# A change to a kernel

A Trainium2 kernel in raw Bass. Each change is traced through the code before it is run; then its result is given, and at the end why.

## The inputs

From the reference program:

~~~python
D_MODEL = 1024
BATCH = 1
SEQ = 128
DEPTH = 1
DEC_BATCH = 1
DEC_SEQ = 512
PAST_LEN = 256
GRID_W = 64
RET_HEADS = 4
RET_KD = D_MODEL // 8
RET_VD = D_MODEL // 4
RET_CHUNK = 128
DIFF_HEADS = 8
DIFF_HD = D_MODEL // 16
Q_BLOCK = 128
ROPE_BASE = 10000.0
N_GROUPS = 4
EXPERTS_PER_GROUP = 8
N_EXPERTS = N_GROUPS * EXPERTS_PER_GROUP
EXPERT_TOP_K = 2
EXPERT_FF = D_MODEL // 4
NORM_EPS = 1e-6
RET_QK_W = RET_HEADS * RET_KD
RET_V_W = RET_HEADS * RET_VD
DIFF_QK_W = DIFF_HEADS * 2 * DIFF_HD
DIFF_V_W = DIFF_HEADS * 2 * DIFF_HD
IN_WIDTHS = (RET_QK_W, RET_QK_W, RET_V_W, RET_V_W, DIFF_QK_W, DIFF_QK_W, DIFF_V_W, D_MODEL, D_MODEL)
IN_SPLITS = tuple(sum(IN_WIDTHS[:i + 1]) for i in range(len(IN_WIDTHS) - 1))
IN_W = sum(IN_WIDTHS)
kernel_name = 'hybrid_retention_diffattn_hmoe_diffusion_step'
F32 = jnp.float32
~~~

The reference program's inputs, by name, type and shape:

~~~text
x_prompt: float32 [1, 128, 1024]
x_sample: float32 [1, 512, 1024]
cache_diff_k: float32 [1, 1, 256, 8, 2, 64]
cache_diff_v: float32 [1, 1, 256, 8, 128]
state_ret_fwd: float32 [1, 1, 4, 128, 256]
state_ret_bwd: float32 [1, 1, 4, 128, 256]
c: float32 [1, 1024]
c_ctx: float32 [1024]
w_ada: float32 [1, 1024, 6144]
b_ada: float32 [1, 6144]
norm1_g: float32 [1, 1024]
norm2_g: float32 [1, 1024]
w_in: float32 [1, 1024, 8192]
ret_decay_fwd: float32 [1, 4]
ret_decay_bwd: float32 [1, 4]
ret_norm_g: float32 [1, 1024]
diff_lambda_q1: float32 [1, 64]
diff_lambda_k1: float32 [1, 64]
diff_lambda_q2: float32 [1, 64]
diff_lambda_k2: float32 [1, 64]
diff_subln_g: float32 [1, 128]
w_ret_o: float32 [1, 1024, 1024]
w_diff_o: float32 [1, 1024, 1024]
w_o: float32 [1, 1024, 1024]
router_group_w: float32 [1, 1024, 4]
router_group_b: float32 [1, 4]
router_expert_w: float32 [1, 1024, 32]
router_expert_b: float32 [1, 32]
moe_w_gate: float32 [1, 32, 1024, 256]
moe_w_up: float32 [1, 32, 1024, 256]
moe_w_down: float32 [1, 32, 256, 1024]
final_norm_g: float32 [1024]
~~~

## The kernel

This version passes the check below. Parts that the changes do not touch are left out, as marked.

~~~python
from contextlib import ExitStack
import numpy as np
import concourse.bass as bass
from concourse import mybir
F32 = mybir.dt.float32
F32R = mybir.dt.float32r
BF16 = mybir.dt.bfloat16
I32 = mybir.dt.int32
U32 = mybir.dt.uint32
ALU = mybir.AluOpType
ACT = mybir.ActivationFunctionType
AXX = mybir.AxisListType.X
P = 128
D = 1024
# ... lines 15 to 20 stand in the diff
AH, DH = 8, 64
CTX = 256
KEYS = 512 + CTX
GRP, EPG, NE, FF = 4, 8, 32, 256
# ... lines 25 to 32 left out
def host_constants():
# ... lines 34 to 53 left out
    at, off = 0, {}
# ... lines 55 to 72 left out
    at, roff = 0, {}
# ... lines 74 to 77 left out
def build(nc, a, o, coff, roff, nconst, nroute):
    ctx = ExitStack()
    with ctx:
# ... lines 81 to 90 left out
        def at(kb, n, kb_end=None):
            v = arena[:, int(kb * KB):int(kb * KB) + n]
            return v
        def split_at(name, kb, k, n, dt=F32R):
            return nc.alloc_sbuf_tensor_at(name, [P, k, n], dt, offset=arena_base + int(kb * 1024))
        def tiles(kb, t, n):
            return at(kb, t * n).rearrange("p (t n) -> p t n", t=t)
        setup_n = coff["ident"][0]
        const, const0 = sb("const", [P, nconst - setup_n]), at(20, setup_n)
        def C(k):
            lo, hi = coff[k]
            return const0[:, lo:hi] if lo < setup_n else const[:, lo - setup_n:hi - setup_n]
# ... lines 103 to 120 stand in the diff
        state_f, state_out = at(50, D), tiles(54, 2, D)
        rqT, rkT = at(62, N512), at(64, N512)
        qf, qb = at(66, N512), at(68, N512)
        sm, ks = at(70, N512), tiles(72, 2, N512)
        square_t = at(76, D)
        qT = [at(50 + 2.5 * i, N512 + P) for i in range(2)]
        kT = [at(58 + 3.5 * i, KEYS + P) for i in range(2)]
        probs = at(67, 2 * KEYS).rearrange("p (c n) -> p c n", c=2)
        mixed = at(73, KEYS)
        mixedT = [at(76 + 3 * i, KEYS) for i in range(2)]
        ada_place = [at(kb, 4 * N512) for kb in (178, 186, 138, 146, 118, 126, 158, 166)]
        ada_slot = lambda i: i if i < KC else i % 2
        ada_turn = lambda i: 1 if i < KC else (i - KC) // 2 + 2
        bias_rows, mod_rows = tiles(50, 3, N512), tiles(56, 3, N512)
        rows = at(62, P)
        rows_t = at(62.5, P)
        ccol = at(63, KC * 32).rearrange("p (k m) -> p k m", k=KC)
        lam_in = at(64, 4 * DH).rearrange("p (v n) -> p v n", v=4)
# ... lines 139 to 163 stand in the diff
            def __init__(self, kb, end):
                self.kb, self.end = kb, end
            def __call__(self, n, dt=F32):
                words = n if dt == F32 else n // 2
                v = at(self.kb, words)
                self.kb += -(-words // 8) / 32
                assert self.kb <= self.end, (self.kb, self.end)
# ... lines 171 to 177 stand in the diff
        e_top = early(NT)
# ... lines 179 to 188 stand in the diff
        hot_row = late(2 * NT * 3 * NE, BF16).rearrange("p (x v n) -> p x v n", v=3, n=NE)
        g_diff = by_tile(late(NT * GRP))
        e_max = late(2 * NT).rearrange("p (k t) -> p k t", k=2)
        g_sum, e_x, e_den = late(NT), late(NT), late(NT)
        rk_s, ob_s, qq, has, place_o = [late(2 * NT) for _ in range(5)]
        cnt, over_at, ov_f, to_f = late(NE), late(NE), late(OVER), late(PAIRS)
        pads = [late(NE + 16) for _ in range(3)]
        over, over_end = pads[0][:, 16:16 + NE], pads[1][:, 16:16 + NE]
        cmp_r = late(2 * NT * 9).rearrange("p (x m) -> p x m", m=9)
# ... lines 198 to 209 left out
        cols = sb("cols", [P, 25])
# ... lines 211 to 231 left out
        ps = ctx.enter_context(nc.psum_tensor("ps", [P, 8, N512], F32))
        B = lambda i: ps[:, i, :]
        psf = ps[:].rearrange("p b n -> p (b n)")
        score = [psf[:, (2 + 2 * c) * N512:(2 + 2 * c) * N512 + KEYS] for c in range(2)]
# ... lines 236 to 242 stand in the diff
        off = dict(rq=0, rk=512, rv0=1024, rv1=1536, rg0=2048, rg1=2560, dq0=3072, dq1=3584, dk0=4096,
                   dk1=4608, dv0=5120, dv1=5632, gr0=6144, gr1=6656, gd0=7168, gd1=7680)
        SECTIONS = ["rq", "rk", "rv0", "rv1", "dq0", "dk0", "dv0", "rg0", "rg1", "gr0", "gr1", "gd0", "gd1", "dq1", "dk1", "dv1",
                    "wr0", "wr1", "wd0", "wd1", "wo0", "wo1"]
# ... lines 247 to 252 stand in the diff
            else:
                m = {"wr": a["w_ret_o"], "wd": a["w_diff_o"], "wo": a["w_o"]}[s[:2]][0]
                c = 512 * int(s[2])
            return m[:, c + N256 * hh:c + N256 * (hh + 1)].rearrange("(k p) n -> p k n", p=P)
        plan = []
        dense = []
        def put_dense(*item):
            plan.append(("dense", len(dense)))
            dense.append(item)
        def emit(item):
            if item[0] in ("cv", "split"):
                plan.append(item)
            else:
                put_dense(*item)
# ... lines 267 to 275 stand in the diff
            return unit(s, 0) + unit(s, 1)
        def transposed(what, t):
            return [x for half in range(2) for x in (("T4", what, t, half), ("split", what, t, half))]
        def with_left(what, items):
            out = transposed(what, 0) + transposed(what, 1)
            for item in items:
                out.append(item)
                if item[0] == "mm" and item[2] + 2 < NT:
                    out += transposed(what, item[2] + 2)
            return out
# ... lines 286 to 288 left out
        for item in with_left("h", unit("rq", 0)) + unit("rq", 1) + [x for s in ("rk", "rv0", "rv1") for x in section(s)]:
# ... lines 290 to 308 left out
        for item in [x for s in ("dq0", "dk0", "dv0") for x in section(s)]:
# ... lines 310 to 315 left out
        for s, hh, half in (("rg0", 0, None), ("rg0", 1, None), ("rg1", 0, 0), ("rg1", 1, 1)):
            for item in unit(s, hh):
                emit(item)
                if half is not None and item[0] == "mm" and item[2]:
                    put_dense("T4", "o", item[2] - 1, half)
            if half is not None:
                put_dense("T4", "o", PT, half)
        def prep(h, i):
            put_dense("T4", "prep", h, i)
        steps = [(h, t) for h in range(AH) for t in range(NT)]
        def attention(half, work):
            for i in range(3):
# ... lines 328 to 338 stand in the diff
                if j:
                    plan.append(("AT", s - 1))
                for item in share[j]:
                    emit(item)
                if t in (1, 2, 3) and h in extra:
                    prep(*extra[h][t - 1])
                if j:
                    plan.append(("PV", s - 1))
                    if t == 0:
                        plan.append(("H", h - 1))
            plan.append(("AT", mine[-1]))
            plan.append(("PV", mine[-1]))
            plan.append(("H", 4 * half + 3))
        attention(0, [x for s in ("gr0", "gr1", "gd0", "gd1") for x in section(s)])
# ... lines 353 to 373 stand in the diff
        for t in range(NT):
            if t + 2 < NT:
                put_dense("mm", "wo1", t + 2, 0)
            if t:
                plan.append(("R", t - 1, 1))
            plan.append(("R", t, 0))
            put_dense("mm", "wo1", t, 1)
            plan.append(("L", t, 0))
# ... lines 382 to 387 left out
        where = {(item[:3] if item[0] == "mm" else item): n for n, item in enumerate(dense)}
        def final_engine(n):
            kind, what = dense[n][0], dense[n][1]
# ... lines 391 to 400 left out
        for item in dense:
# ... lines 402 to 404 left out
        for item in dense:
# ... lines 406 to 408 left out
        split_n = {x: n + 1 for n, x in enumerate(splits)}
        x1_done, x1_most, k = {}, {}, 0
        for item in dense:
# ... lines 412 to 415 left out
                    x1_most[item[2]] = k
        wr_items = [n for n, item in enumerate(dense) if item[0] == "mm" and item[1][:2] == "wr"]
        spill_at = {}
# ... lines 419 to 426 stand in the diff
        sc_before = 0
        order = {}
        in_bank = {}
        for e in plan:
# ... lines 431 to 447 left out
        rope_done, gate_done, merged = sem("rope_done"), sem("gate_done"), sem("merged")
# ... lines 449 to 453 left out
        tanh_done = sem("tanh_done")
        w_rounded, w_split, x_rounded, x_split = sem("w_rounded"), sem("w_split"), sem("x_rounded"), sem("x_split")
        st_gate, ld_gr, ld_gd = [sem(f"st_gate{i}") for i in range(4)], [sem(f"ld_gr{i}") for i in range(4)], sem("ld_gd")
# ... lines 457 to 471 left out
        (ov_free, ov_idx, ov_x, ov_w, ov_xt, ov_xr, ov_gu, ov_tanh, ov_half, ov_act, ov_aT, ov_ar, ov_dn, ov_y,
         ov_st) = (sem("ov_" + x) for x in ("free", "idx", "x", "w", "xt", "xr", "gu", "tanh", "half",
# ... lines 474 to 481 left out
        def wait_freed(eng, n):
            e, v = freed[n]
            eng.wait_ge(freed_a if e == "A" else freed_d, v)
        def free(ins, n):
            ins.then_inc(freed_a if freed[n][0] == "A" else freed_d, 1)
        @block.sync
        def _(sp):
# ... lines 489 to 502 left out
            def load_w(i):
                if i >= 2:
                    sp.wait_ge(pe_dense, end_of[i - 2] + 1)
                sp.dma_start(w_raw[i % 2], section_source(*UNITS[i])).then_inc(ld_w[i % 2], 16)
# ... lines 507 to 522 left out
            def mod_out():
                for r in (1, 2):
                    sp.wait_ge(ada_rows, r + 1)
                    for j in range(4):
                        c0 = (4 * r + j) * N512
                        sp.dma_start(mod_dram[:, c0:c0 + N512], mod_rows[32 * j:32 * j + 2, r, :]).then_inc(st_mod, 16)
# ... lines 529 to 539 left out
            def keys_out(half):
                c0 = N512 * half
                wait_freed(sp, where[("mm", f"dk{half}", PT)])
                sp.dma_start(o["out_k"][0, 0].rearrange("t h c d -> t (h c d)")[:, c0:c0 + N512], dk[:, PT, :]).then_inc(st_kv[half], 16)
            def values_out(half):
                c0 = N512 * half
# ... lines 546 to 562 stand in the diff
                sp.dma_start(ctx_v, a["cache_diff_v"][0, 0].rearrange("(t p) h d -> p t (h d)", p=P)[:, :, c0:c0 + N512]).then_inc(ld_ctx[half], 16)
            def residual():
                sp.wait_ge(pe_pv, 40)
                wait_freed(sp, wr_items[-1])
# ... lines 567 to 574 left out
            def load_gate_up(e, slot):
                for g, w in enumerate((a["moe_w_gate"], a["moe_w_up"])):
                    sp.dma_start(w_gu[slot][:, g, :, :], w[0, e].rearrange("(p k) f -> p k f", p=P)).then_inc(ld_gu[slot], 16)
            def load_down(e, slot):
                sp.dma_start(w_dn[slot], a["moe_w_down"][0, e].rearrange("(p k) n -> p k n", p=P)).then_inc(ld_dn[slot], 16)
# ... lines 580 to 582 left out
            for e in plan:
# ... lines 584 to 595 left out
                elif e[0] == "N" and e[1] < NT - 2:
                    t = e[1]
                    sp.wait_ge(h2_ready, t + 1)
                    sp.dma_start(h2_dram[t * P:(t + 1) * P, :], h2[t % 2]).then_inc(st_h2[t % 2], 16)
# ... lines 600 to 612 left out
                elif e[0] == "dense":
# ... lines 614 to 627 left out
                    if n == last_of["dv1"]:
                        for x in st_gate:
# ... lines 630 to 632 left out
                    elif n == last_of["wr1"]:
                        sp.wait_ge(pe_dense, n + 1)
                        sp.dma_start(gd_t, gates_dram[1]).then_inc(ld_gd, 16)
                    elif n == last_of["wo1"]:
# ... lines 637 to 643 stand in the diff
                            sp.dma_start(shift2[:, i, :], mod_dram[i, 3 * D:4 * D].partition_broadcast(P)).then_inc(ld_row2, 16)
            sp.wait_ge(pe_logits, NT)
            load_gate_up(5, 5)
            load_down(4, 4)
# ... lines 648 to 677 left out
            with sp.If(n_over > 0):
                with sp.Fori(0, OVER // 2) as j:
                    with sp.If(n_over > 2 * j):
                        sp.wait_ge(ov_free, j + 1)
                        for i in range(2):
                            e = sp.value_load(ov_exp[0:1, bass.ds(2 * j + i, 1)], min_val=0, max_val=NE - 1)
                            for g, w in enumerate((a["moe_w_gate"], a["moe_w_up"])):
                                sp.dma_start(w_gu[i][:, g, :, :], w[0, bass.ds(e, 1)].rearrange("o (p k) f -> p (o k) f", p=P)).then_inc(ov_w, 16)
                            sp.dma_start(w_dn[i], a["moe_w_down"][0, bass.ds(e, 1)].rearrange("o (p k) n -> p (o k) n", p=P)).then_inc(ov_w, 16)
# ... lines 687 to 704 left out
        def _(pe):
# ... lines 706 to 730 left out
            def dense_item(n):
                item = dense[n]
# ... lines 733 to 735 left out
                if item[0] == "mm":
                    _, s, t, hh = item
                    i = unit_at[(s, hh)]
                    if t == 0:
# ... lines 740 to 751 stand in the diff
                        h, i = t, half
                        c0 = P * (h % 4)
                        hf = h // 4
                        if i == 0:
                            pe.wait_ge(rope_done, rope_at[(f"dq{hf}", PT - 1)])
                            src = [dq[:, q, c0:c0 + P] for q in range(4)]
                        elif i == 1:
                            pe.wait_ge(rope_done, rope_at[(f"dk{hf}", PT - 1)])
                            src = [dk[:, q, c0:c0 + P] for q in range(4)]
                        else:
                            pe.wait_ge(ld_ctx[hf], 32)
                            wait_freed(pe, where[("mm", f"dk{hf}", PT)])
                            src = [ctx_k[:, 0, c0:c0 + P], ctx_k[:, 1, c0:c0 + P], dk[:, PT, c0:c0 + P], dq[:, PT, c0:c0 + P]]
                    else:
                        if what == "h":
                            pe.wait_ge(xn_ready, t + 1)
                            buf = xn
# ... lines 769 to 780 stand in the diff
                mm.then_inc(pe_dense, 1)
            def update(e):
                _, u, half, b = e
                dirn, t = UPDATES[u]
# ... lines 785 to 817 left out
            for e in plan:
# ... lines 819 to 877 left out
                elif e[0] == "S":
                    s = e[1]
                    h, t = steps[s]
                    if t == 0:
                        wait_freed(pe, where[("T4", "prep", h, 2)])
# ... lines 883 to 909 left out
                elif e[0] == "PV":
                    s = e[1]
                    h, t = steps[s]
                    c0 = P * (h % 4)
# ... lines 914 to 916 left out
                    if t == 0:
                        wait_freed(pe, where[("mm", f"dv{h // 4}", PT)])
# ... lines 919 to 1061 left out
        def _(act):
# ... lines 1063 to 1068 left out
            act.activation(rows_t[0:16, :], rows[0:16, :], ACT.Tanh, scale=0.5).then_inc(act_set, 1)
# ... lines 1070 to 1076 left out
            act.activation(dec_e[:], dec_n[:], ACT.Exp, scale=-1.0).then_inc(act_set, 1)
# ... lines 1078 to 1088 left out
            def scale_copy(dst, src, s, b=None):
                if b is None:
                    return act.activation(dst, src, ACT.Copy, scale=s)
                return act.activation(dst, src, ACT.Identity, scale=s, bias=b)
            def dense_item(n):
                item = dense[n]
                src = B(n % 2)
                if item[0] == "T4":
                    if freed[n][0] != "A":
                        return
                    _, what, t, half = item
                    act.wait_ge(pe_dense, n + 1)
                    if what == "prep":
                        h, i = t, half
                        if i == 0:
                            if h < 2:
                                act.wait_ge(dve_set, 8)
                            ins = act.copy(qT[h % 2][:, 0:N512], src)
                        elif i == 1:
                            ins = act.copy(kT[h % 2][:, 0:512], src)
                        else:
                            act.copy(kT[h % 2][:, 512:KEYS + P], src[:, 0:3 * P])
                            ins = act.copy(qT[h % 2][:, N512:N512 + P], src[:, 3 * P:4 * P])
                    else:
                        s = 1 if t == PT else 0
                        if what == "h":
# ... lines 1115 to 1132 stand in the diff
                kind = s[:2]
# ... lines 1134 to 1140 stand in the diff
                        act.wait_ge(pe_rt, NT)
# ... lines 1142 to 1148 stand in the diff
                    if v == 0:
                        act.wait_ge(gate_done, len(gate_at))
                    if v >= 4:
                        act.wait_ge(st_gate[v % 4], 16 * (v // 4))
                    free(act.activation(gate_t[:, v % 4, :], src, ACT.Tanh, scale=0.5), n)
                    return
                if kind == "dv" or kind == "dk":
                    if s[2] == "1" and t == PT:
                        act.wait_ge(st_kv[0], 16 * 2)
                if s == "dq0" and t == 0:
                    act.wait_ge(dve_set, 6)
                dst = {"rq": rq, "rk": rk, "rv": rv, "dq": dq, "dk": dk, "dv": dv}[kind]
# ... lines 1161 to 1169 stand in the diff
                elif e[0] == "split":
                    high_part(*e[1:])
                elif e[0] == "Q":
                    t = e[1]
# ... lines 1174 to 1188 left out
                elif e[0] == "cv":
                    i = e[1]
                    act.wait_ge(ld_w[i % 2], 16 * (i // 2 + 1))
                    act.copy(w_hi[i % 2][:], w_raw[i % 2]).then_inc(w_rounded, 1)
                elif e[0] == "RT":
# ... lines 1194 to 1203 left out
                    act.copy(rkT, B(3)).then_inc(rt_read, 1)
                elif e[0] == "O":
# ... lines 1206 to 1208 left out
                    act.copy(ret[:, e[1], N512:D], B(6)).then_inc(o_read, 1)
                elif e[0] == "S":
# ... lines 1211 to 1216 left out
                    for c in range(2):
                        act.activation(probs[:, c, 0:n], score[c][:, 0:n], ACT.Exp, bias=neg_mx[:, s % 2, c:c + 1],
                                       scale=DH ** -0.5, accum_out=den[:, s % 2, c:c + 1]).then_inc(exp_done, 1)
                elif e[0] == "AT":
                    s = e[1]
                    act.wait_ge(pe_at, s + 1)
                    if steps[s][1] < PT:
                        act.copy(mixedT[s % 2][:, 0:N512], B(6))
                        act.copy(mixedT[s % 2][:, N512:KEYS], B(7)[:, 0:CTX]).then_inc(at_read, 1)
                    else:
                        act.copy(mixedT[s % 2][:, 0:P], B(6)[:, 0:P]).then_inc(at_read, 1)
# ... lines 1228 to 1236 left out
            act.wait_ge(pe_dense, last_of["wo1"] + 1)
            act.copy(before_b, R("before"))
            act.copy(ones_b, R("ones")).then_inc(route_a, 1)
            for t in (NT - 2, NT - 1):
                act.wait_ge(h2_ready, t + 1)
                act.dma_start(h2_dram[t * P:(t + 1) * P, :], h2[t % 2]).then_inc(st_h2[t % 2], 16)
# ... lines 1243 to 1245 left out
            act.activation(hot_row[:, :, 1, :], hot_x, ACT.Copy, scale=R("place")).then_inc(route_a, 1)
# ... lines 1247 to 1253 left out
            def pair_gate(p, par):
                act.wait_ge(pe_gu, p + 1)
                act.activation(act_t[:, par, :], B(2 + par)[:, 0:FF], ACT.Tanh, scale=0.5).then_inc(gu_tanh, 1)
            def pair_hidden(p, par):
                act.wait_ge(pe_aT, p + 1)
                act.copy(act_aT[par], B(4)[:, 0:2 * P].rearrange("p (k n) -> p k n", k=2)).then_inc(aT_read, 1)
            def pair_rows(p, par, turn, first=False):
# ... lines 1261 to 1263 left out
                act.copy(y_out[:, par, 0:N512], B(5)).then_inc(y_a, 1)
            def whole(p, par, turn, first=False, last=False):
# ... lines 1266 to 1287 left out
            with act.If(n_over > 0):
                with act.Fori(0, OVER // 2) as j:
                    with act.If(n_over > 2 * j):
# ... lines 1291 to 1295 left out
                        act.activation(act_t[:, 0, :], B(2)[:, 0:FF], ACT.Tanh, scale=0.5).then_inc(ov_tanh, 1)
                        act.wait_ge(ov_aT, j + 1)
                        act.copy(act_aT[0], B(4)[:, 0:2 * P].rearrange("p (k n) -> p k n", k=2)).then_inc(ov_ar, 1)
                        act.wait_ge(ov_dn, j + 1)
                        act.copy(y_out[:, 0, 0:N512], B(5)).then_inc(ov_y, 1)
# ... lines 1301 to 1304 left out
            def scaled_out(t):
                act.wait_ge(fin_rstd, t + 1)
                act.wait_ge(fin_scaled, t + 1)
                act.activation(y2[:, t, :], y2[:, t, :], ACT.Copy, scale=rstd[:, t:t + 1]).then_inc(fin_ready, 1)
# ... lines 1309 to 1315 left out
        def _(dve):
# ... lines 1317 to 1371 left out
            def dense_item(n):
                item = dense[n]
                src = B(n % 2)
                if item[0] == "T4":
                    if freed[n][0] != "D":
                        return
                    _, what, t, half = item
                    dve.wait_ge(pe_dense, n + 1)
                    s = 1 if t == PT else 0
                    if what in ("h", "o"):
# ... lines 1382 to 1397 stand in the diff
                kind = s[:2]
                c0 = N512 * int(s[2]) if len(s) > 2 else 0
                if kind in ("dq", "dk") and t < PT and hh == 1:
                    wait_freed(dve, n)
                    x = (dq if kind == "dq" else dk)[:, t, :].rearrange("p (g a i f) -> p g a i f", g=8, a=2, i=2)
# ... lines 1403 to 1408 left out
                    for i in range(4):
                        ins = dve.tensor_tensor(tmp[i], x[:, :, :, i // 2, :], cs[i % 2], ALU.mult)
                    link(ins)
                    dve.tensor_tensor(x[:, :, :, 0, :], tmp[0], tmp[3], ALU.subtract)
                    ins = dve.tensor_tensor(x[:, :, :, 1, :], tmp[1], tmp[2], ALU.add)
                    ins.then_inc(rope_done, 1)
                elif kind == "rg":
                    u = gate_at[item[1:]]
                    c0 += N256 * hh
# ... lines 1418 to 1424 stand in the diff
                                      ALU.mult).then_inc(gate_done, 1)
# ... lines 1426 to 1447 stand in the diff
                    dve.wait_ge(ld_x1, 16 * NT)
                    dve.wait_ge(ld_g1, 32)
                    m = merge_t[:, n % 2, :]
                    if n_out[0]:
                        dve.wait_ge(x1_ready, n_out[0])
                    n_out[0] += 1
                    free(dve.tensor_tensor(m, src[:, 0:N256], g1_rows[:, 1 if t == PT else 0, c0:c0 + N256], ALU.mult), n)
                    wait_freed(dve, n)
# ... lines 1456 to 1464 stand in the diff
                    dve.wait_ge(ld_row2, 16 * 4)
                    for i in range(2):
                        ins = dve.scalar_tensor_tensor(out=scale2[:, i, :], in0=scale2[:, i, :], scalar=1.0, in1=n2_row,
# ... lines 1468 to 1475 left out
                dve.tensor_tensor(h2[t % 2], h2[t % 2], shift2[:, i, :], ALU.add).then_inc(h2_ready, 1)
# ... lines 1477 to 1479 left out
                for u in range(NT - 1) if t < PT else (t,):
                    ins = dve.scalar_tensor_tensor(out=logits[:, u, :], in0=logit_out(u), scalar=rstd[:, u:u + 1],
# ... lines 1482 to 1500 left out
            for e in plan:
# ... lines 1502 to 1513 left out
                elif e[0] == "cv":
                    i = e[1]
                    dve.wait_ge(w_rounded, i + 1)
                    dve.tensor_tensor(w_lo[i % 2][:], w_raw[i % 2], w_hi[i % 2][:].bitcast(F32), ALU.subtract).then_inc(w_split, 1)
# ... lines 1518 to 1520 left out
                elif e[0] == "U":
                    _, u, half, b = e
# ... lines 1523 to 1532 left out
                    else:
                        for i in range(2):
# ... lines 1535 to 1538 left out
                            ins = dve.scalar_tensor_tensor(out=new[:, h * RV:(h + 1) * RV], in0=old[:, h * RV:(h + 1) * RV],
# ... lines 1540 to 1604 left out
            dve.tensor_tensor(g_diff, lgrp, over_last(g_max, GRP), ALU.subtract).then_inc(route_d, 1)
# ... lines 1606 to 1621 left out
            dve.tensor_tensor(e_x, e_max[:, 1, :], e_max[:, 0, :], ALU.subtract).then_inc(route_d, 1)
# ... lines 1623 to 1625 left out
            for k in range(2):
                ins = dve.tensor_tensor(by_choice(prod, NE)[:, k, :, :], hot[:, k, :, :], rank, ALU.mult)
# ... lines 1628 to 1668 left out
            for v, value in enumerate((R("from_row"), R("to_row"), w_x)):
                ins = dve.tensor_tensor(by_block[:, :, v, :], own_block, over_last(value, OVER), ALU.mult)
# ... lines 1671 to 1684 left out
            def silu_up(src, par, wait, done, column):
                ins = dve.scalar_tensor_tensor(out=act_s[:, par, :], in0=act_t[:, par, :], scalar=1.0, in1=src[:, 0:FF],
# ... lines 1687 to 1745 left out
        def _(pool):
# ... lines 1747 to 1755 left out
            def keys(u):
# ... lines 1757 to 1761 left out
                wait_freed(pool, where[("mm", "rv1", PT)])
# ... lines 1763 to 1867 left out
~~~

## The check

Each version is built for the chip and then run in the instruction-level simulator with its race detector on. The run must end, and the outputs must be finite and agree with the reference within bounds. A version can fail by a data race, a semaphore race, a deadlock, NaN or inf, wrong values, a read of memory that it has not written, or a refusal by the build. The simulator fills memory that was never written with NaN and refuses most reads of bytes that still belong to an earlier tile.

## Change 1, to the kernel above

~~~diff
--- before.py
+++ after.py
@@ -15,6 +15,8 @@
 KC = D // P
 NT = 5
 PT = NT - 1
+TOK = NT * P
+TH = TOK // 2
 N512 = 512
 N256 = 256
 RH, RK, RV = 4, 128, 256
@@ -103,18 +105,20 @@
         dq, dk, dv = tiles(0, NT, N512), tiles(10, NT, N512), tiles(20, NT, N512)
         rq, rk = tiles(30, NT, N512), tiles(40, NT, N512)
         ctx_k, ctx_v = tiles(30, 2, N512), tiles(34, 2, N512)
-        gate_t, gate_p = tiles(38, 4, N256), tiles(42, 2, N256)
+        gate_t, gate_p = tiles(38, 4, TH), tiles(43, 2, N256)
         rope_t = tiles(82, 4, 256)
         w_raw = [split_at(f"w_loaded{i}", 86 + 16 * i, KC, N256, F32)[:] for i in range(2)]
         w_lo = [split_at(f"w_low{i}", 86 + 16 * i, KC, N256) for i in range(2)]
         w_hi = [split_at(f"w_high{i}", 94 + 16 * i, KC, N256) for i in range(2)]
+        cols_of = lambda kb: at(kb, KC * TOK).rearrange("p (k n) -> p k n", k=KC)
         left = {}
-        for kind, whole_kb, high_kb in (("h", 158, 118), ("o", 138, 118), ("od", 118, 178), ("m", 178, 138)):
-            left[kind] = (split_at(kind + "_whole", whole_kb, NT, D, F32), split_at(kind + "_high", high_kb, NT, D),
-                          split_at(kind + "_low", whole_kb, NT, D))
-        rv, gd_t = tiles(138, NT, D), tiles(138, NT, D)
+        for kind, whole_kb, high_kb in (("h", 158, 118), ("o", 138, 118), ("m", 158, 138)):
+            left[kind] = (split_at(kind + "_whole", whole_kb, KC, TOK, F32), split_at(kind + "_high", high_kb, KC, TOK),
+                          split_at(kind + "_low", whole_kb, KC, TOK))
+        left["od"] = (split_at("od_whole", 118, NT, D, F32), split_at("od_high", 178, NT, D), split_at("od_low", 118, NT, D))
+        rv, gd_t = tiles(138, NT, D), cols_of(138)
         xn = tiles(0, NT, D)
-        merge = tiles(158, NT, D)
+        merge = cols_of(158)
         od = tiles(178, NT, D)
         states_b = tiles(178, 4, D)
         ret = tiles(178, NT, D)
@@ -139,25 +143,26 @@
         decay_e = at(65, 8 * P).rearrange("p (h n) -> p h n", h=8)
         x1 = tiles(0, NT, D)
         g1_rows = tiles(20, 2, D)
-        merge_t = tiles(76, 2, N256)
+        merge_t, gated = tiles(76, 2, N256), at(76, 3 * P)
         x1T = [at(118 + 4 * i, D).rearrange("p (k t) -> p k t", k=KC) for i in range(2)]
         x1_square = at(126, D)
         logits = at(134, NT * 36).rearrange("p (t n) -> p t n", t=NT)
         logit_bias = at(134.75, 2 * 36).rearrange("p (s n) -> p s n", s=2)
-        scale2, shift2 = tiles(162, 2, D), tiles(170, 2, D)
-        h2 = [at(158, D), at(80, D)]
+        scale2, shift2 = tiles(182, 2, D), tiles(190, 2, D)
+        h2 = [at(178, D), at(80, D)]
         n2_row = h2[1]
         assert nroute <= 2 * KB
         route = at(78, nroute)
         R = lambda k: route[:, roff[k][0]:roff[k][1]]
         rw = at(84, KC * 36).rearrange("p (k n) -> p k n", k=KC)
         rb = at(85.25, 36)
-        w_gu = [at(k, KC * 2 * FF).rearrange("p (g k f) -> p g k f", k=KC, g=2) for k in (28, 52, 86, 138, 162, 118)]
-        w_dn = [at(k, 2 * D).rearrange("p (k n) -> p k n", k=2) for k in (44, 68, 102, 110, 20, 154)]
-        xg, xgT = tiles(178, 2, D), [at(186 + 4 * i, D).rearrange("p (k n) -> p k n", k=KC) for i in range(2)]
+        w_gu = [at(k, KC * 2 * FF).rearrange("p (g k f) -> p g k f", k=KC, g=2) for k in (28, 52, 86, 138, 182, 118)]
+        w_dn = [at(k, 2 * D).rearrange("p (k n) -> p k n", k=2) for k in (44, 68, 102, 110, 20)]
+        w_dn.append(at(150, 2 * 6 * D).rearrange("p (k n) -> p k n", k=2)[:, :, D:2 * D])
+        xg, xgT = tiles(158, 2, D), [at(166 + 4 * i, D).rearrange("p (k n) -> p k n", k=KC) for i in range(2)]
         y_out = tiles(76, 2, D)
         act_t, act_s = tiles(134, 2, FF), tiles(136, 2, FF)
-        act_a, act_aT = tiles(194, 2, FF), [at(196 + i, 2 * P).rearrange("p (k n) -> p k n", k=2) for i in range(2)]
+        act_a, act_aT = tiles(174, 2, FF), [at(176 + i, 2 * P).rearrange("p (k n) -> p k n", k=2) for i in range(2)]
         g2_rows, fin_row = tiles(138, 2, D), at(146, D)
         y1, y2 = tiles(28, NT, D), tiles(86, NT, D)
         class Scratch:
@@ -171,7 +176,7 @@
                 return v if dt == F32 else v.bitcast(dt)
         by_choice = lambda v, n: v.rearrange("p (k t n) -> p k t n", k=2, t=NT)
         by_tile = lambda v: v.rearrange("p (t n) -> p t n", t=NT)
-        early = Scratch(178, 186)
+        early = Scratch(158, 166)
         g_max, g_top = early(NT), early(NT)
         g_eq, g_hot = by_tile(early(NT * GRP)), by_tile(early(NT * GRP))
         e_m, e_eq = by_tile(early(NT * NE)), by_tile(early(NT * NE))
@@ -179,10 +184,10 @@
         prod = early(2 * NT * NE)
         before_b, ones_b, any_b = early(P, BF16), early(P, BF16), early(NT * NE, BF16)
         tile_f = early(PAIRS)
-        first = Scratch(186, 190)
+        first = Scratch(166, 170)
         hot_rank_f = first(2 * NT * BLK).rearrange("p (x n) -> p x n", n=BLK)
         hot_w = first(2 * NT * NE).rearrange("p (x n) -> p x n", n=NE)
-        late = Scratch(190, 198)
+        late = Scratch(170, 178)
         hot_x = late(2 * NT * NE).rearrange("p (x n) -> p x n", n=NE)
         hot = hot_x.rearrange("p (k t) n -> p k t n", k=2)
         hot_rank = late(2 * NT * BLK, BF16).rearrange("p (x n) -> p x n", n=BLK)
@@ -236,7 +241,7 @@
         pv_out, pv_square = B(7)[:, CTX:CTX + P], B(7)[:, CTX + P:CTX + 2 * P]
         logit_out = lambda t: B(7 if t == PT else 2)[:, t * 36:(t + 1) * 36]
         h2_dram = nc.dram_tensor("h2_rows", [NT * P, D], F32).ap()
-        gates_dram = nc.dram_tensor("gates", [2, P, NT, D], F32).ap()
+        gates_dram = nc.dram_tensor("gates", [2, P, KC, TOK], F32).ap()
         y_dram = nc.dram_tensor("y_rows", [2 * NT * P, D], F32).ap()
         mod_dram = nc.dram_tensor("mod_rows_dram", [2, 6 * D], F32).ap()
         w_in = a["w_in"][0]
@@ -247,6 +252,11 @@
         UNITS = [(s, hh) for s in SECTIONS for hh in range(2)]
         unit_at = {u: i for i, u in enumerate(UNITS)}
         LEFT = lambda s: {"wr": "o", "wd": "od", "wo": "m"}.get(s[:2], "h")
+        BY_COLUMN = ("gr", "gd", "wr", "wd")
+        LAST = lambda s: 3 if s[:2] in BY_COLUMN else PT
+        def block_of(s, j, hh):
+            lo, n = ((0, 3 * P), (3 * P, 2 * P))[j % 2] if s[:2] == "wd" else (TH * (j % 2), TH)
+            return 4 * int(s[2]) + 2 * hh + j // 2, slice(lo, lo + n), n
         def section_source(s, hh):
             if s in off:
                 m, c = w_in, off[s]
@@ -267,9 +277,9 @@
         def unit(s, hh):
             out = []
             i = unit_at[(s, hh)]
-            for t in range(NT):
+            for t in range(LAST(s) + 1):
                 out.append(("mm", s, t, hh))
-                if t == 2 and i + 1 < len(UNITS):
+                if t == LAST(s) // 2 and i + 1 < len(UNITS):
                     out.append(("cv", i + 1))
             return out
         def section(s):
@@ -328,11 +338,12 @@
                 prep(4 * half, i)
             mine = [s for s in range(len(steps)) if steps[s][0] // 4 == half]
             extra = {4 * half + h: [(4 * half + h + 1, i) for i in range(3)] for h in range(3)}
-            products = sum(item[0] == "mm" for item in work)
+            weight = lambda item: 5 if item[0] == "mm" else 2 if item[0] == "T4" else 0
+            products = sum(weight(item) for item in work)
             share, k = [[] for _ in mine], 0
             for item in work:
-                k += item[0] == "mm"
-                share[max(k - 1, 0) * len(mine) // products].append(item)
+                share[min(max(k, 0) * len(mine) // products, len(mine) - 1)].append(item)
+                k += weight(item)
             for j, s in enumerate(mine):
                 h, t = steps[s]
                 plan.append(("S", s))
@@ -353,21 +364,30 @@
         for s in ["dq1", "dk1", "dv1"]:
             for item in section(s):
                 emit(item)
+        half_of = lambda what, t, half: [("T4", what, t, half), ("split", what, t, half)]
         split_o = lambda t: [("split", "o", t, half) for half in range(2)]
-        for item in split_o(0):
+        for t in range(3):
+            for item in split_o(t):
+                emit(item)
+        first = unit("wr0", 0)
+        first[1:1] = split_o(3) + split_o(4)
+        attention(1, first + unit("wr0", 1) + section("wr1") + [x for t in range(NT) for x in half_of("od", t, 0)])
+        plan.append(("att_end",))
+        opening = unit("wd0", 0)
+        opening[1:1] = half_of("od", 3, 1) + half_of("od", 4, 1)
+        m_piece = None
+        for item in [x for t in range(3) for x in half_of("od", t, 1)] + opening + unit("wd0", 1) + section("wd1"):
             emit(item)
-        first = []
-        for item in unit("wr0", 0):
-            first += [item] + (split_o(item[2] + 1) if item[0] == "mm" and item[2] + 1 < NT else [])
-        attention(1, first + unit("wr0", 1) + section("wr1"))
-        plan.append(("att_end",))
-        for n, item in enumerate(with_left("od", unit("wd0", 0)) + unit("wd0", 1) + section("wd1")):
-            emit(item)
-            if item[0] == "mm" and item[1:] in (("wd0", 1, 1), ("wd0", 2, 1), ("wd0", 3, 1), ("wd0", 4, 1)):
-                plan.append(("W", item[2] - 1))
-            if item == ("mm", "wd1", 2, 0):
-                plan.append(("LB",))
-        for item in with_left("m", unit("wo0", 0)) + unit("wo0", 1):
+            if item[0] == "mm":
+                if m_piece:
+                    emit(m_piece)
+                m_piece = ("split", "m", block_of(*item[1:])[0], item[2] % 2)
+                if item[1] == "wd0" and item[3] == 1:
+                    plan.append(("W", item[2]))
+                if item == ("mm", "wd1", 2, 0):
+                    plan.append(("LB",))
+        emit(m_piece)
+        for item in section("wo0"):
             emit(item)
         for item in (("mm", "wo1", 0, 0), ("mm", "wo1", 1, 0), ("cv", len(UNITS) - 1)):
             emit(item)
@@ -419,8 +439,26 @@
         for item in dense:
             if item[0] == "mm" and item[1][:2] in ("gr", "gd"):
                 spill_at[item[1:]] = len(spill_at)
-        last_of = {s: where[("mm", s, PT)] for s in SECTIONS}
-        unit_end = {n: unit_at[(item[1], item[3])] for n, item in enumerate(dense) if item[0] == "mm" and item[2] == PT}
+        last_of = {s: where[("mm", s, LAST(s))] for s in SECTIONS}
+        unit_end = {n: unit_at[(item[1], item[3])] for n, item in enumerate(dense) if item[0] == "mm" and item[2] == LAST(item[1])}
+        merged_at = {}
+        for item in dense:
+            if item[0] == "mm" and item[1][:2] == "wd":
+                merged_at[(block_of(*item[1:])[0], item[2] % 2)] = len(merged_at) + 1
+        def splits_needed(s, t):
+            if s == "rq":
+                return split_n[("h", t, 1)]
+            if s == "wo0":
+                return split_n[("m", KC - 1, 0 if t < 3 else 1)]
+            what, tiles_in = ("o" if s == "wr0" else "od"), (range(3) if t % 2 == 0 else range(NT))
+            return max(split_n[(what, u, half)] for u in tiles_in for half in range(2))
+        def piece(what, v, t, half):
+            if what == "m":
+                sl = (slice(0, 3 * P), slice(3 * P, TOK))[half]
+                return v[:, t, sl]
+            if what == "od":
+                return v[:, t, N512 * half:N512 * (half + 1)]
+            return v[:, 4 * half:4 * half + 4, t * P:(t + 1) * P]
         end_of = {i: n for n, i in unit_end.items()}
         n_u = {}
         u_before = 0
@@ -546,17 +584,17 @@
                 wait_freed(sp, where[("mm", f"dv{half}", PT)])
                 sp.dma_start(o["out_v"][0, 0].rearrange("t h d -> t (h d)")[:, c0:c0 + N512], dv[:, PT, :]).then_inc(st_kv[half], 16)
             def gate_out(n):
-                _, s, t, hh = dense[n]
+                _, s, j, hh = dense[n]
                 v = spill_at[dense[n][1:]]
-                c0 = N512 * int(s[2]) + N256 * hh
+                cb, sl, _ = block_of(s, j, hh)
                 wait_freed(sp, n)
-                sp.dma_start(gates_dram[0 if s[:2] == "gr" else 1, :, t, c0:c0 + N256], gate_t[:, v % 4, :]).then_inc(st_gate[v % 4], 16)
+                sp.dma_start(gates_dram[0 if s[:2] == "gr" else 1, :, cb, sl], gate_t[:, v % 4, :]).then_inc(st_gate[v % 4], 16)
             def load_gate(v):
-                _, s, t, hh = dense[wr_items[v]]
-                c0 = N512 * int(s[2]) + N256 * hh
+                _, s, j, hh = dense[wr_items[v]]
+                cb, sl, _ = block_of(s, j, hh)
                 if v >= 4:
                     wait_freed(sp, wr_items[v - 4])
-                sp.dma_start(gate_t[:, v % 4, :], gates_dram[0, :, t, c0:c0 + N256]).then_inc(ld_gr[v % 4], 16)
+                sp.dma_start(gate_t[:, v % 4, :], gates_dram[0, :, cb, sl]).then_inc(ld_gr[v % 4], 16)
             def load_ctx(half):
                 c0 = N512 * half
                 sp.dma_start(ctx_k, a["cache_diff_k"][0, 0].rearrange("(t p) h c d -> p t (h c d)", p=P)[:, :, c0:c0 + N512]).then_inc(ld_ctx[half], 16)
@@ -637,7 +675,7 @@
                         sp.wait_ge(pe_dense, n + 1)
                         load_expert(2, 2)
                         load_expert(3, 3)
-                    elif item == ("T4", "m", PT, 1):
+                    elif n == last_of["wd1"]:
                         sp.wait_ge(pe_dense, n + 1)
                         for i in range(2):
                             sp.dma_start(scale2[:, i, :], mod_dram[i, 4 * D:5 * D].partition_broadcast(P)).then_inc(ld_row2, 16)
@@ -740,12 +778,21 @@
                         pe.wait_ge(w_split, i + 1)
                     kind = LEFT(s)
                     if s in ("rq", "wr0", "wd0", "wo0") and hh == 0:
-                        pe.wait_ge(x_split, split_n[(kind, t, 1)])
+                        pe.wait_ge(x_split, splits_needed(s, t))
                     _, x_hi, x_lo = left[kind]
+                    _, sl, width = block_of(s, t, hh) if s[:2] in BY_COLUMN else (0, slice(t * P, (t + 1) * P), N256)
                     for k in range(KC):
-                        for j, (x, w) in enumerate(((x_hi, w_hi), (x_hi, w_lo), (x_lo, w_hi))):
-                            mm = pe.matmul(out[:, 0:N256], x[:, t, k * P:(k + 1) * P], w[i % 2][:, k, :],
-                                           start=(k == 0 and j == 0), stop=(k == KC - 1 and j == 2))
+                        for j, (x, w) in enumerate(((x_hi, w_hi), (x_lo, w_hi), (x_hi, w_lo))):
+                            if kind == "od":
+                                tokens = x[:, sl.start // P:sl.stop // P, k * P:(k + 1) * P]
+                            else:
+                                tokens = x[:, k, sl]
+                            if s[:2] in BY_COLUMN:
+                                fixed, moving = w[i % 2][:, k, (t // 2) * P:(t // 2 + 1) * P], tokens
+                            else:
+                                fixed, moving = tokens, w[i % 2][:, k, :]
+                            mm = pe.matmul(out[:, 0:width] if kind != "od" else out[:, 0:width].rearrange("p (t n) -> p t n", n=P),
+                                           fixed, moving, start=(k == 0 and j == 0), stop=(k == KC - 1 and j == 2))
                 else:
                     _, what, t, half = item
                     if what == "prep":
@@ -769,12 +816,9 @@
                         elif what == "o":
                             pe.wait_ge(gate_done, gate_at[(f"rg{half}", t, 1)])
                             buf = ret
-                        elif what == "od":
+                        else:
                             pe.wait_ge(od_scaled, 4 * (half + 1))
                             buf = od
-                        else:
-                            pe.wait_ge(merged, 3 * NT + t + 1)
-                            buf = merge
                         src = [buf[:, t, (4 * half + k) * P:(4 * half + k + 1) * P] for k in range(4)]
                     for k in range(4):
                         mm = pe.transpose(out[:, k * P:(k + 1) * P], src[k], ident)
@@ -1115,18 +1159,15 @@
                             act.wait_ge(dve_set, 7)
                             for k in range(4):
                                 kk = 4 * half + k
-                                ins = scale_copy(left["h"][0][:, t, kk * P:(kk + 1) * P], src[:, k * P:(k + 1) * P],
+                                ins = scale_copy(left["h"][0][:, kk, t * P:(t + 1) * P], src[:, k * P:(k + 1) * P],
                                                  mul1[:, kk, s:s + 1], modc[:, kk, s:s + 1])
                         elif what == "o":
                             for k in range(4):
                                 kk = 4 * half + k
-                                ins = scale_copy(left["o"][0][:, t, kk * P:(kk + 1) * P], src[:, k * P:(k + 1) * P], cols[:, 16 + kk:17 + kk])
-                        elif what == "od":
-                            if t == 0:
-                                wait_freed(act, where[("mm", "wr1", PT)])
+                                ins = scale_copy(left["o"][0][:, kk, t * P:(t + 1) * P], src[:, k * P:(k + 1) * P], cols[:, 16 + kk:17 + kk])
+                        else:
+                            wait_freed(act, last_of["wr1"])
                             ins = scale_copy(left["od"][0][:, t, N512 * half:N512 * (half + 1)], src, cols[:, 24:25])
-                        else:
-                            ins = scale_copy(left["m"][0][:, t, N512 * half:N512 * (half + 1)], src, 0.5)
                     free(ins, n)
                     return
                 _, s, t, hh = item
@@ -1134,7 +1175,7 @@
                 if kind in ("wr", "wd", "wo"):
                     return
                 act.wait_ge(pe_dense, n + 1)
-                src = src[:, 0:N256]
+                src = src[:, 0:TH if kind in ("gr", "gd") else N256]
                 if kind == "rg":
                     u = gate_at[item[1:]] - 1
                     if u == 0:
@@ -1142,7 +1183,7 @@
                         act.wait_ge(u_keys, len(UPDATES))
                     if u >= 2:
                         act.wait_ge(gate_done, u - 1)
-                    act.activation(gate_t[:, u % 2, :], src, ACT.Tanh, scale=0.5).then_inc(tanh_done, 1)
+                    act.activation(gate_t[:, u % 2, 0:N256], src, ACT.Tanh, scale=0.5).then_inc(tanh_done, 1)
                     return
                 if kind in ("gr", "gd"):
                     v = spill_at[item[1:]]
@@ -1161,9 +1202,13 @@
                 c0 = N256 * hh + (N512 * int(s[2]) if kind == "rv" else 0)
                 free(act.copy(dst[:, t, c0:c0 + N256], src), n)
             def high_part(what, t, half):
-                wait_freed(act, where[("T4", what, t, half)])
-                c = slice(N512 * half, N512 * (half + 1))
-                act.copy(left[what][1][:, t, c], left[what][0][:, t, c]).then_inc(x_rounded, 1)
+                whole, high = piece(what, left[what][0], t, half), piece(what, left[what][1], t, half)
+                if what == "m":
+                    act.wait_ge(merged, merged_at[(t, half)])
+                    scale_copy(high, whole, 0.5).then_inc(x_rounded, 1)
+                else:
+                    wait_freed(act, where[("T4", what, t, half)])
+                    act.copy(high, whole).then_inc(x_rounded, 1)
             for e in plan:
                 if e[0] == "dense":
                     dense_item(e[1])
@@ -1382,16 +1427,14 @@
                         for k in range(4):
                             kk = 4 * half + k
                             if what == "h":
-                                ins = dve.tensor_scalar(left["h"][0][:, t, kk * P:(kk + 1) * P], src[:, k * P:(k + 1) * P],
+                                ins = dve.tensor_scalar(left["h"][0][:, kk, t * P:(t + 1) * P], src[:, k * P:(k + 1) * P],
                                                         mul1[:, kk, s:s + 1], modc[:, kk, s:s + 1], ALU.mult, ALU.add)
                             else:
-                                ins = dve.tensor_scalar(left["o"][0][:, t, kk * P:(kk + 1) * P], src[:, k * P:(k + 1) * P],
+                                ins = dve.tensor_scalar(left["o"][0][:, kk, t * P:(t + 1) * P], src[:, k * P:(k + 1) * P],
                                                         cols[:, 16 + kk:17 + kk], None, ALU.mult)
                     else:
-                        if what == "od" and t == 0:
-                            wait_freed(dve, where[("mm", "wr1", PT)])
-                        ins = dve.tensor_scalar(left[what][0][:, t, N512 * half:N512 * (half + 1)], src,
-                                                cols[:, 24:25] if what == "od" else 0.5, None, ALU.mult)
+                        wait_freed(dve, last_of["wr1"])
+                        ins = dve.tensor_scalar(left["od"][0][:, t, N512 * half:N512 * (half + 1)], src, cols[:, 24:25], None, ALU.mult)
                     free(ins, n)
                     return
                 _, s, t, hh = item
@@ -1418,7 +1461,7 @@
                     dve.wait_ge(tanh_done, u)
                     if u == 1:
                         dve.wait_ge(o_normed, NT)
-                    free(dve.scalar_tensor_tensor(out=gate_p[:, u % 2, :], in0=gate_t[:, (u - 1) % 2, :], scalar=1.0,
+                    free(dve.scalar_tensor_tensor(out=gate_p[:, u % 2, :], in0=gate_t[:, (u - 1) % 2, 0:N256], scalar=1.0,
                                                   in1=src[:, 0:N256], op0=ALU.add, op1=ALU.mult), n)
                     wait_freed(dve, n)
                     dve.tensor_tensor(ret[:, t, c0:c0 + N256], ret[:, t, c0:c0 + N256], gate_p[:, u % 2, :],
@@ -1426,22 +1469,22 @@
                 elif kind == "wr":
                     dve.wait_ge(pe_dense, n + 1)
                     v = wr_items.index(n)
-                    c0 += N256 * hh
+                    cb, sl, _ = block_of(s, t, hh)
                     dve.wait_ge(ld_gr[v % 4], 16 * (v // 4 + 1))
-                    free(dve.scalar_tensor_tensor(out=merge[:, t, c0:c0 + N256], in0=gate_t[:, v % 4, :], scalar=1.0,
-                                                  in1=src[:, 0:N256], op0=ALU.add, op1=ALU.mult), n)
+                    free(dve.scalar_tensor_tensor(out=merge[:, cb, sl], in0=gate_t[:, v % 4, :], scalar=1.0,
+                                                  in1=src[:, 0:TH], op0=ALU.add, op1=ALU.mult), n)
                 elif kind == "wd":
-                    c0 += N256 * hh
+                    cb, sl, width = block_of(s, t, hh)
                     dve.wait_ge(pe_dense, n + 1)
                     dve.wait_ge(ld_gd, 16)
-                    m = merge_t[:, n % 2, :]
+                    m = gated[:, 0:width]
                     if n_merged[0]:
                         dve.wait_ge(merged, n_merged[0])
                     n_merged[0] += 1
-                    free(dve.scalar_tensor_tensor(out=m, in0=gd_t[:, t, c0:c0 + N256], scalar=1.0, in1=src[:, 0:N256],
+                    free(dve.scalar_tensor_tensor(out=m, in0=gd_t[:, cb, sl], scalar=1.0, in1=src[:, 0:width],
                                                   op0=ALU.add, op1=ALU.mult), n)
                     wait_freed(dve, n)
-                    dve.tensor_tensor(merge[:, t, c0:c0 + N256], merge[:, t, c0:c0 + N256], m, ALU.add).then_inc(merged, 1)
+                    dve.tensor_tensor(merge[:, cb, sl], merge[:, cb, sl], m, ALU.add).then_inc(merged, 1)
                 elif kind == "wo":
                     c0 += N256 * hh
                     dve.wait_ge(pe_dense, n + 1)
@@ -1456,9 +1499,12 @@
                     dve.tensor_tensor(x1[:, t, c0:c0 + N256], x1[:, t, c0:c0 + N256], m, ALU.add).then_inc(x1_ready, 1)
             def low_part(what, t, half):
                 dve.wait_ge(x_rounded, split_n[(what, t, half)])
-                c = slice(N512 * half, N512 * (half + 1))
-                whole, high, low = left[what]
-                dve.tensor_tensor(low[:, t, c], whole[:, t, c], high[:, t, c].bitcast(F32), ALU.subtract).then_inc(x_split, 1)
+                whole, high, low = (piece(what, v, t, half) for v in left[what])
+                if what == "m":
+                    dve.scalar_tensor_tensor(out=low, in0=whole, scalar=0.5, in1=high.bitcast(F32), op0=ALU.mult,
+                                             op1=ALU.subtract).then_inc(x_split, 1)
+                else:
+                    dve.tensor_tensor(low, whole, high.bitcast(F32), ALU.subtract).then_inc(x_split, 1)
             def router_input(t):
                 if t == 0:
                     dve.wait_ge(ld_route, 16 * 6)
~~~

### Trace

1. Hunks in order.
 - Constants: TOK = 640, TH = 320.
 - Arena: `gate_t` to 38–43 KiB, `gate_p` to 43–45. h, o and m become [KC, TOK]; m whole/low move to 158 and high stays at 138. od keeps [NT, D]. `gd_t` and `merge` are column views at 138 and 158.
 - `gated` is added at 76. `scale2`, `shift2`, `h2[0]` go to 182–198 and 178–182; `w_gu[4]` to 182; `w_dn[5]` is split; `xg`, `xgT`, `act_a`, `act_aT` and routing scratch move down 20 KiB.
 - `gates_dram` becomes [2, P, KC, TOK].
 - Plan: gr/gd/wr/wd have 4 items per unit; od half 0 is transposed inside attention; the m transposes go, and m splits follow each wd item.
 - Bookkeeping: `last_of`, `unit_end`, `merged_at`, `splits_needed`, `piece`.
 - SP: gate DMAs by column block; scale2 loads triggered at `last_of["wd1"]`.
 - PE: weights stationary for by-column sections; waits on `x_split`.
 - ACT and DVE: evacuations, high and low parts.

2. Matmul shapes. gr/gd/wr: fixed `w[i % 2][:, k, (t // 2) * P:...]` is [128,128] and moving is `x[:, k, sl]`, 320 wide. wd: j even gives 0:384, odd 384:640; tokens `x[:, 0:3, ...]` or `x[:, 3:5, ...]`, and the output is rearranged to (3 or 2) × 128. The largest output is 384 fp32 = 1536 B, within one 2 KiB bank, the limit the Trainium skill's PSUM page gives. Column block: wr1, hh=1, j=3 gives 4+2+1 = 7. The first product alone has start, the last alone has stop. Legal.

3. Contraction meaning. wd output partitions are features of block cb, so `merge[:, cb, sl]` is [feature, token]. wo uses `x[:, k, t*P:(t+1)*P]` as stationary with `w[:, k, :]`, whose rows are k·128+p. Block k of m meets block k of the weights. The factor 0.5 moves from the removed transpose into `scale_copy(high, whole, 0.5)` and `scalar=0.5 ... ALU.subtract`, so high + low = 0.5·merge. Values agree.

4. `gate_p` now reaches 45 KiB, inside `rk` (40–50). Might rk still be read? The first gate tanh waits `pe_rt, NT` and `u_keys, len(UPDATES)`, and DVE writes `gate_p` only after `tanh_done`. For gr, v == 0 waits for all of `gate_done`, so the wider `gate_t` slots are free. Closed.

5. h and o now scatter each tile over all 20 KiB. h at 158 and 118 lies over ada slots 4 to 7. `ada_slot` uses these only for i < 8, the first turn; later turns use slots 0 and 1 at 178 and 186. The evacuation needs `mul1`/`modc`, so ACT waits `dve_set, 7`; the first 2048 columns appear to be that first turn. o at 138 lies over `rv`: transposing o waits `gate_done` for rg, behind `o_normed, NT`. The rg loop emits no retention event, so PE reads of rv stand earlier in its stream, and matmuls complete in program order by the TensorE page. The exact retention plan is left out.

6. o splits. The first three tiles are emitted after dv1; ACT has by then waited on `pe_dense` for the dv1 items before copying them out, so h_high at 118 is free. wr0 j=0 reads tokens 0–320 and waits for tiles 0–2 (0–384); j=1 waits for all five. `first[1:1]` puts splits 3 and 4 between these, writing tokens 384–640 while PE reads 0–320. Disjoint.

7. Shares in attention(1): 16·5 + 5·2 = 90. First item k=0, share 0; the splits and mm 1 at k=5 give 100//90 = 1; the od transposes start at k=80, share 17; the last split has k=90, giving 20 limited to 19. Order is kept and no index overruns.

8. od half 0 during attention. Are the bytes free? `od_whole` at 118 overlies o_high; both engines wait for `last_of["wr1"]` freed, after PE's last read. `od_high[t, half]` occupies exactly `od[t, half]`; the split waits until that transpose is evacuated. Heads 4–7 write columns 512–1023, which half 0 does not touch. PE waits `od_scaled` 4, then 8 for half 1. wd0 j=0 reads tiles 0–2 while splits write tiles 3 and 4; j=1 waits for all.

9. m_high overlies `gd_t`, both [KC, TOK] at 138. wd block (cb, half) and m `piece` use the same slices, 0:384 and 384:640. ACT waits `merged, merged_at[(t, half)]`: values 1, 2, …, 32. Each increment follows `wait_freed(dve, n)`, hence the gd_t read. Block 0 half 0 is 1, block 7 half 1 is 32. The high write follows its own gate's last read.

10. m_low overwrites merge in place. DVE waits `x_rounded`, so ACT has read whole; each element reads and writes its own address. wo0 t = 0, 1, 2 waits `("m", 7, 0)`, behind which all half 0 pieces stand; t = 3, 4 waits `("m", 7, 1)`. Correct.

11. Cycle between split and product? Plan: mm j, mm j+1, split j. DVE merges j before reaching split j; ACT's split j needs only that merge. PE's j+1 needs no m split, only banks, weights and, in wd0's first unit, od splits that stand before it in the plan. No cycle.

12. `gated` is one buffer. Each write waits `merged, n_merged[0]`, hence the previous read. At wo0, could `merge_t` at 76 be written while the last `gated` is read? The last split m (7,1) makes DVE wait `x_rounded`, behind merged 32, before wo. The first wd follows all attention PE reads of `mixedT` through `pe_dense`.

13. Late regions. scale2, shift2 and h2[0] lie in od_high; SP waits `pe_dense` of the last wd1, and DVE's `ld_row2` precedes their use. Routing scratch lies in m_low; ACT's `before_b` waits for wo1. `w_dn[5]`: k=0 at 154–158, k=1 at 150+28 = 178–182, so it overlays h2[0] just as 154–162 did before, and w_gu[4] overlays scale2/shift2. Extents end at 198, as od's do.

14. Counts. Spilled gates fall from 40 to 32 and wr items from 20 to 16. The `st_gate` total wait under `for x in st_gate:` and the trigger for `load_gate` are left out; a fixed 160 would hang against 128, but nothing printed shows one. W still gets 0..3, and `("mm", "wd1", 2, 0)` still exists for LB.

15. Forecast: no fault appears in the printed lines. The riskiest new access is ACT's m_high write over `gd_t` while wd runs; `act.wait_ge(merged, merged_at[(t, half)])` with identical slices closes it. The remaining doubt is the unseen gate-store count. A pass is expected.

Verdict before the run: it passes the check (chance of passing: 77 in 100).

### Result

The version read memory that it had not written, or went out of bounds.

~~~text
RuntimeError: Attempt to read data for sbuf tensor m_whole_61 (id: 20) accessed memory that's potentially conflicting with
  - arena (line 89, 
~~~

## Trying a fix

The message, cut after "arena (line 89,", refuses a read through the tensor `m_whole_61` (id 20) because its bytes conflict with `arena`. The address is right, but the tensor name is not. `merge = cols_of(158)` is an arena view, and the wr and wd evacuations write it. Before change 1, transposes wrote `left["m"][0]` before `high_part` read it. Change 1 removed them, so `scale_copy(high, whole, 0.5)` reads bytes at 158 KiB that were last written through `arena`. The `whole` operand in `low_part` has the same slip. The repair must make writer and reader use one tensor. Binding `merge` to `left["m"][0]`, which has the same [KC, TOK] shape and address, mends both reads and the wd read-modify-write. The h, o and od pieces are written through their own whole tensors.

~~~diff
--- before.py
+++ after.py
@@ -119,5 +119,5 @@
         rv, gd_t = tiles(138, NT, D), cols_of(138)
         xn = tiles(0, NT, D)
-        merge = cols_of(158)
+        merge = left["m"][0]
         od = tiles(178, NT, D)
         states_b = tiles(178, 4, D)
~~~

After the patch wr writes `m_whole`, wd reads and writes it, and both split halves read it, so every reader matches the last writer. Addresses, waits and counts stay the same. The gate stores and reloads lie behind the run already, since a merged piece was being read. A risk remains in the moved late regions and in left-out lines that may use `merge` or the old places. A pass is likely. Chance of passing: 86 in 100.

The patched version passed the check.

The pass confirms the binding: the removed copy stays removed, and no overlap or part of the change is given up. By the code, the patched version, which was not run on a chip, moves the same bytes in the same order, so the patch only quiets the check. The wd read-modify-write needed no mending: `merge[:, cb, sl]` stood on both sides. By the code, reading `merge` in `high_part` and `low_part` should also serve.

## Why change 1 failed

The rule comes from the check: most reads of bytes that still belong to one tensor's write are refused when made under another tensor's name. Before the change, `scale_copy(left["m"][0]...` on ACT or the `left[what][0]` form on DVE wrote the whole tensor under the name that the split then read. By the code, a chip would read the same bytes either way, with `merged` ordering the write before the read.

The trace in hindsight. Step 9 tested when m's high part is written but not under which name its source was. Step 10, "m_low overwrites merge in place", treated `whole` and `merge` as one object, though `split_at` calls `nc.alloc_sbuf_tensor_at` and `cols_of` slices `arena`. Step 1 listed m's whole and `merge` both at 158 and the removed m transposes, yet no step asked who now writes `left["m"][0]`.

Step 15 named the m_high write over `gd_t` as riskiest; the failing access was the read of `whole`. Its "no fault appears in the printed lines" was false, since the missing writer is visible in them. Its remaining doubt, step 14's unseen gate-store count, was not the fault: the patched version passed with that count unedited. Step 11's order of splits and products holds. Steps 9 and 12 miscount `merged`: wd0 and wd1 have two units each with four items a unit, so `merged_at` runs from 1 to 16, block 7 half 1 is 16, and the last wait stands behind merged 16, not 32. The order that they argue from is not changed by this.

To carry over. When a change deletes the copy that filled a separately allocated tensor and lets another view of the same address stand in, check that every remaining read uses the tensor name under which the bytes were written. Matching addresses and a correct semaphore do not satisfy this checker.
